# A change to a kernel

A Trainium2 kernel in Tile. Each change is traced through the code before it is run; then its result is given, and at the end why.

## The reference

~~~python
import numpy as np
def setup_inputs():
    batch, seq, dim = 32, 512, 1024
    return {
        "x": np.random.randn(batch, seq, dim).astype(np.float32),
    }
def reference(x: np.ndarray) -> np.ndarray:
    relu_x = np.maximum(x, 0)
    return np.sum(relu_x, axis=-1).astype(np.float32)
import numpy as _np_drawn
_drawn = setup_inputs
def setup_inputs():
    _np_drawn.random.seed(223192317)
    return _drawn()
~~~

## The kernel

This version passes the check below.

~~~python
import concourse.bass as bass
import concourse.tile as tile
from concourse import mybir
F32 = mybir.dt.float32
RELU = mybir.ActivationFunctionType.Relu
MAX, ADD = mybir.AluOpType.max, mybir.AluOpType.add
P = 128
ROWS = 16
NBUF = 3
TWO = [[16], [16], [8, 8], [8, 8], [8, 8], [7, 7], []]
ACT = [0, 0, 0, 0, 0, 2, 8]
DVE = [0, 0, 0, 0, 0, 0, 8]
TAIL = [8, 4]
HEAD, MIDDLE = 254, 518
LAST_DVE, LAST_ACT = 252, 151
MIDDLE_ACT, END_ACT = 214, 321
EARLY = 1
def kernel_body(tc: tile.TileContext, x: bass.AP, out: bass.AP):
    nc = tc.nc
    sems = Semaphores(tc)
    tc.close()
    tc.compile()
    nc.cur_bb = nc.bb_map[tc.start_bb_name]
    body = nc.cur_bb.bb.instructions
    ends = list(body)
    body.clear()
    n_stores = relu_sum(nc, sems, x, out)
    body.extend(ends)
    nc.cur_bb = nc.bb_map[tc.start_bb_name + "_end"]
    nc.cur_bb.bb.instructions.clear()
    nums = sorted(s.num for s in (*sems.loads, sems.act, sems.dve))
    cleared = range(nums[0], nums[-1] + 1)
    assert len(cleared) == len(nums)
    nc.sync.sem_clear(cleared)
    nc.sync.wait_ge(sems.stored, 16 * n_stores).then_inc(sems.stored, -16 * n_stores)
    open_without_barrier(tc, EARLY)
class Semaphores:
    def __init__(self, tc: tile.TileContext):
        n = len(TWO) + len(TAIL) + 4
        self.loads = [tc.alloc_semaphore(f"load{i}") for i in range(n)]
        self.act = tc.alloc_semaphore("act")
        self.dve = tc.alloc_semaphore("dve")
        self.end = self.loads[-1]
        self.stored = tc.alloc_semaphore("stored")
def relu_sum(nc, sems: Semaphores, x: bass.AP, out: bass.AP):
    x_flat = x.flatten_outer_dims()
    N, D = x_flat.shape
    NT = N // P
    NB = len(TWO)
    assert N == P * NT == P * ROWS * (NB + 1)
    assert sum(TAIL) == ROWS - 4
    assert HEAD + MIDDLE + LAST_DVE == D and HEAD == 2 + LAST_DVE
    bufs = [nc.alloc_sbuf_tensor(f"io{i}", [P, ROWS, D], F32) for i in range(NBUF)]
    res = nc.alloc_sbuf_tensor("res", [P, NT], F32)
    n_last = LAST_DVE + LAST_ACT
    last = nc.alloc_sbuf_tensor("last", [P, 2 + n_last + 2], F32)
    N1 = P * ROWS
    xf = x_flat[:N1].rearrange("(p m) d -> p m d", p=P)
    xv = x_flat[N1:].rearrange("(p m) d -> p m d", p=P)
    o_flat = out.rearrange("b s -> (b s)")
    of = o_flat[:N1].rearrange("(p m) -> p m", p=P)
    ov = o_flat[N1:].rearrange("(p m) -> p m", p=P)
    def rows(m, n):
        if m < ROWS:
            return xf[:, m : m + n, :]
        return xv[:, m - ROWS : m - ROWS + n, :]
    def sums(m, n):
        if m < ROWS:
            return of[:, m : m + n], res[:, m : m + n]
        return ov[:, m - ROWS : m - ROWS + n], res[:, m : m + n]
    n_load = n_act = n_dve = n_store = 0
    def load(dst, src, after=None):
        nonlocal n_load
        dma = nc.sync.dma_start(out=dst, in_=src)
        if after:
            dma.wait_op(sems.dve, after[1], "sem-ge")
        dma.then_inc(sems.loads[n_load], 16)
        n_load += 1
        return sems.loads[n_load - 1]
    def store(m, n, act, sem, count):
        nonlocal n_store
        dst, src = sums(m, n)
        if act:
            nc.sync.wait_ge(sems.act, act)
        nc.sync.dma_start(out=dst, in_=src).wait_op(sem, count, "sem-ge").then_inc(
            sems.stored, 16
        )
        n_store += 1
    def act_part(ap, accum_out, after):
        nc.scalar.activation(out=ap, in_=ap, func=RELU, accum_out=accum_out).wait_op(
            *after, "sem-ge"
        ).then_inc(sems.end, 1)
    def dve_part(ap, accum_out, after):
        i = nc.vector.tensor_scalar(
            out=ap,
            in0=ap,
            scalar1=0.0,
            scalar2=None,
            op0=MAX,
            op1=ADD,
            accum_out=accum_out,
        )
        if after is not None:
            i.wait_op(*after, "sem-ge")
        i.then_inc(sems.end, 1)
    def clamp(ap, loaded):
        nonlocal n_act
        if n_act == 0:
            nc.scalar.preload_act_table(RELU).wait_op(loaded, 16, "sem-ge")
            loaded = None
        i = nc.scalar.activation(out=ap, in_=ap, func=RELU)
        if loaded is not None:
            i.wait_op(loaded, 16, "sem-ge")
        i.then_inc(sems.act, 1)
        n_act += 1
    def total(ap, m, n):
        nonlocal n_dve
        nc.vector.tensor_reduce(
            out=res[:, m : m + n], in_=ap, axis=mybir.AxisListType.X, op=ADD
        ).wait_op(sems.act, n_act, "sem-ge").then_inc(sems.dve, 1)
        n_dve += 1
    def act_row(ap, accum_out, loaded):
        nonlocal n_act
        i = nc.scalar.activation(out=ap, in_=ap, func=RELU, accum_out=accum_out)
        if loaded is not None:
            i.wait_op(loaded, 16, "sem-ge")
        i.then_inc(sems.act, 1)
        n_act += 1
    def dve_row(ap, accum_out, loaded):
        nonlocal n_dve
        i = nc.vector.tensor_scalar(
            out=ap,
            in0=ap,
            scalar1=0.0,
            scalar2=None,
            op0=MAX,
            op1=ADD,
            accum_out=accum_out,
        )
        if loaded is not None:
            i.wait_op(loaded, 16, "sem-ge")
        i.then_inc(sems.dve, 1)
        n_dve += 1
    freed = []
    m = 0
    for j in range(NB):
        buf = bufs[j % NBUF]
        loaded = load(buf[:, :, :], rows(m, ROWS), j >= NBUF and freed[j - NBUF])
        c = 0
        act_waits = dve_waits = loaded
        for n in TWO[j]:
            clamp(buf[:, c : c + n, :], act_waits)
            total(buf[:, c : c + n, :], m + c, n)
            act_waits = None
            c += n
        for _ in range(ACT[j]):
            act_row(buf[:, c, :], res[:, m + c : m + c + 1], act_waits)
            act_waits = None
            c += 1
        for _ in range(DVE[j]):
            dve_row(buf[:, c, :], res[:, m + c : m + c + 1], dve_waits)
            dve_waits = None
            c += 1
        assert c == ROWS
        freed.append((n_act, n_dve))
        m += ROWS
    buf = bufs[NB % NBUF]
    c = 0
    for n in TAIL:
        loaded = load(
            buf[:, c : c + n, :], rows(m, n), None if c else freed[NB - NBUF]
        )
        for i in range(n):
            if i % 2 == 0 or (n == 8 and i == 7):
                act_row(buf[:, c, :], res[:, m : m + 1], loaded if i == 0 else None)
            else:
                dve_row(buf[:, c, :], res[:, m : m + 1], loaded if i == 1 else None)
            c += 1
            m += 1
    flat = buf[:, :, :].rearrange("p c d -> p (c d)")
    src = rows(m, 4).rearrange("p c d -> p (c d)")
    at = c * D
    head = 2 * D + HEAD
    middle = head + MIDDLE
    end = middle + n_last
    loaded = load(flat[:, at : at + head], src[:, :head])
    act_row(buf[:, c, :], res[:, m : m + 1], loaded)
    sums_act = n_act
    dve_row(buf[:, c + 1, :], res[:, m + 1 : m + 2], loaded)
    sums_dve = n_dve
    clamped = flat[:, at + 2 * D : at + head]
    nc.gpsimd.tensor_scalar(
        out=clamped, in0=clamped, scalar1=0.0, scalar2=None, op0=MAX
    ).wait_op(loaded, 16, "sem-ge").then_inc(sems.end, 1)
    for lo, hi, n, first, second in (
        (end, 4 * D, END_ACT, 2 + n_last, 3 + n_last),
        (head, middle, MIDDLE_ACT, 0, 1),
    ):
        loaded = load(flat[:, at + lo : at + hi], src[:, lo:hi])
        act_part(flat[:, at + lo : at + lo + n], last[:, first : first + 1], (loaded, 16))
        dve_part(flat[:, at + lo + n : at + hi], last[:, second : second + 1], (loaded, 16))
    loaded = load(last[:, 2 : 2 + n_last], src[:, middle:end])
    assert loaded is sems.end
    store(0, ROWS, freed[0][0], sems.dve, freed[0][1])
    store(ROWS, NT - ROWS - 2, sums_act, sems.dve, sums_dve)
    all_there = (sems.end, 16 + 5)
    nc.vector.scalar_tensor_tensor(
        out=clamped,
        in0=last[:, : 2 + LAST_DVE],
        scalar=0.0,
        in1=clamped,
        op0=MAX,
        op1=ADD,
        accum_out=res[:, NT - 2 : NT - 1],
    ).wait_op(*all_there, "sem-ge").then_inc(sems.end, 1)
    act_part(last[:, 2 + LAST_DVE :], res[:, NT - 1 : NT], all_there)
    store(NT - 2, 2, 0, sems.end, 16 + 5 + 2)
    return n_store
def open_without_barrier(tc: tile.TileContext, n_loads: int):
    SP = mybir.EngineType.SP
    blocks = tc.nc.main_func.blocks
    opening = blocks[0].instructions
    body = next(b for b in blocks if b.name == tc.start_bb_name).instructions
    for i in list(opening):
        if isinstance(i, (mybir.InstDrain, mybir.InstEventSemaphore)):
            opening.remove(i)
    loads = [i for i in body if i.engine == SP][:n_loads]
    for i in loads:
        assert isinstance(i, mybir.InstDMACopy)
        body.remove(i)
    at = next(n for n, i in enumerate(opening) if i.engine == SP)
    opening[at:at] = loads
_INS = ['x']
_OUTS = [((32, 512), 'float32')]
def kernel(**inputs):
    import numpy as _np
    import concourse.bacc as _bacc
    import concourse.tile as _tile
    from concourse import mybir as _mybir
    from concourse.bass_utils import run_bass_kernel_spmd as _run
    nc = _bacc.Bacc("TRN2", target_bir_lowering=False, num_devices=1)
    arrays, args = {}, []
    for name in _INS:
        a = _np.ascontiguousarray(inputs[name])
        if a.dtype.kind in "iu":
            a = a.astype(_np.int64)
        arrays[f"in_{name}_dram"] = a
        args.append(nc.dram_tensor(f"in_{name}_dram", a.shape, _mybir.dt.from_np(a.dtype), kind="ExternalInput").ap())
    for i, (shape, dtype) in enumerate(_OUTS):
        dt = _mybir.dt.from_np(_np.dtype(dtype))
        args.append(nc.dram_tensor(f"out_{i}_dram", shape, dt, kind="ExternalOutput").ap())
    with _tile.TileContext(nc) as tc:
        kernel_body(tc, *args)
    r = _run(nc, [arrays], core_ids=[0])
    got = tuple(r.results[0][f"out_{i}_dram"] for i in range(len(_OUTS)))
    return got[0]
~~~

## The check

Each version is built for the chip and then run in the instruction-level simulator with its race detector on. The run must end, and the outputs must be finite and agree with the reference within bounds. A version can fail by a data race, a semaphore race, a deadlock, NaN or inf, wrong values, a read of memory that it has not written, or a refusal by the build. The simulator fills memory that was never written with NaN and refuses most reads of bytes that still belong to an earlier tile. Tile gives a tile its slot at its first write; tiles of one tag take their slots in the order in which the code first writes them, while other ready work may be reordered; a deadlock over slots is found when the kernel is built.

## Change 1, to the kernel above

~~~diff
--- before.py
+++ after.py
@@ -11,9 +11,11 @@
 ACT = [0, 0, 0, 0, 0, 2, 8]
 DVE = [0, 0, 0, 0, 0, 0, 8]
 TAIL = [8, 4]
-HEAD, MIDDLE = 254, 518
-LAST_DVE, LAST_ACT = 252, 151
-MIDDLE_ACT, END_ACT = 214, 321
+HEAD = 254
+HEAD_ACT = 516
+FIRST, FIRST_ACT = 573, 240
+LAST_ACT = 180
+BLOCK = 32
 EARLY = 1
 def kernel_body(tc: tile.TileContext, x: bass.AP, out: bass.AP):
     nc = tc.nc
@@ -28,7 +30,7 @@
     body.extend(ends)
     nc.cur_bb = nc.bb_map[tc.start_bb_name + "_end"]
     nc.cur_bb.bb.instructions.clear()
-    nums = sorted(s.num for s in (*sems.loads, sems.act, sems.dve))
+    nums = sorted(s.num for s in (*sems.loads, sems.act, sems.dve, sems.pool))
     cleared = range(nums[0], nums[-1] + 1)
     assert len(cleared) == len(nums)
     nc.sync.sem_clear(cleared)
@@ -40,6 +42,7 @@
         self.loads = [tc.alloc_semaphore(f"load{i}") for i in range(n)]
         self.act = tc.alloc_semaphore("act")
         self.dve = tc.alloc_semaphore("dve")
+        self.pool = tc.alloc_semaphore("pool")
         self.end = self.loads[-1]
         self.stored = tc.alloc_semaphore("stored")
 def relu_sum(nc, sems: Semaphores, x: bass.AP, out: bass.AP):
@@ -49,17 +52,24 @@
     NB = len(TWO)
     assert N == P * NT == P * ROWS * (NB + 1)
     assert sum(TAIL) == ROWS - 4
-    assert HEAD + MIDDLE + LAST_DVE == D and HEAD == 2 + LAST_DVE
+    assert HEAD + HEAD + HEAD_ACT == D
     bufs = [nc.alloc_sbuf_tensor(f"io{i}", [P, ROWS, D], F32) for i in range(NBUF)]
     res = nc.alloc_sbuf_tensor("res", [P, NT], F32)
-    n_last = LAST_DVE + LAST_ACT
-    last = nc.alloc_sbuf_tensor("last", [P, 2 + n_last + 2], F32)
+    n_last = D - FIRST
+    split = nc.alloc_sbuf_tensor("split", [P, FIRST], F32)
+    last = nc.alloc_sbuf_tensor("last", [P, 2 + n_last], F32)
+    halves = nc.alloc_sbuf_tensor("halves", [P, 4], F32)
+    column = nc.alloc_sbuf_tensor("column", [P, BLOCK], F32)
+    across = nc.alloc_sbuf_tensor("across", [P, BLOCK], F32)
     N1 = P * ROWS
     xf = x_flat[:N1].rearrange("(p m) d -> p m d", p=P)
-    xv = x_flat[N1:].rearrange("(p m) d -> p m d", p=P)
+    N2 = N - P
+    xv = x_flat[N1:N2].rearrange("(p m) d -> p m d", p=P)
+    xl = x_flat[N2:]
     o_flat = out.rearrange("b s -> (b s)")
     of = o_flat[:N1].rearrange("(p m) -> p m", p=P)
-    ov = o_flat[N1:].rearrange("(p m) -> p m", p=P)
+    ov = o_flat[N1:N2].rearrange("(p m) -> p m", p=P)
+    ol = o_flat[N2:].rearrange("(b i) -> b i", i=BLOCK)
     def rows(m, n):
         if m < ROWS:
             return xf[:, m : m + n, :]
@@ -86,23 +96,6 @@
             sems.stored, 16
         )
         n_store += 1
-    def act_part(ap, accum_out, after):
-        nc.scalar.activation(out=ap, in_=ap, func=RELU, accum_out=accum_out).wait_op(
-            *after, "sem-ge"
-        ).then_inc(sems.end, 1)
-    def dve_part(ap, accum_out, after):
-        i = nc.vector.tensor_scalar(
-            out=ap,
-            in0=ap,
-            scalar1=0.0,
-            scalar2=None,
-            op0=MAX,
-            op1=ADD,
-            accum_out=accum_out,
-        )
-        if after is not None:
-            i.wait_op(*after, "sem-ge")
-        i.then_inc(sems.end, 1)
     def clamp(ap, loaded):
         nonlocal n_act
         if n_act == 0:
@@ -141,6 +134,7 @@
             i.wait_op(loaded, 16, "sem-ge")
         i.then_inc(sems.dve, 1)
         n_dve += 1
+    nc.gpsimd.memset(column[:, :], 0.0).then_inc(sems.pool, 1)
     freed = []
     m = 0
     for j in range(NB):
@@ -178,43 +172,66 @@
             c += 1
             m += 1
     flat = buf[:, :, :].rearrange("p c d -> p (c d)")
-    src = rows(m, 4).rearrange("p c d -> p (c d)")
+    src = rows(m, 3).rearrange("p c d -> p (c d)")
     at = c * D
     head = 2 * D + HEAD
-    middle = head + MIDDLE
-    end = middle + n_last
+    end = 3 * D
     loaded = load(flat[:, at : at + head], src[:, :head])
     act_row(buf[:, c, :], res[:, m : m + 1], loaded)
-    sums_act = n_act
     dve_row(buf[:, c + 1, :], res[:, m + 1 : m + 2], loaded)
-    sums_dve = n_dve
     clamped = flat[:, at + 2 * D : at + head]
     nc.gpsimd.tensor_scalar(
         out=clamped, in0=clamped, scalar1=0.0, scalar2=None, op0=MAX
-    ).wait_op(loaded, 16, "sem-ge").then_inc(sems.end, 1)
-    for lo, hi, n, first, second in (
-        (end, 4 * D, END_ACT, 2 + n_last, 3 + n_last),
-        (head, middle, MIDDLE_ACT, 0, 1),
-    ):
-        loaded = load(flat[:, at + lo : at + hi], src[:, lo:hi])
-        act_part(flat[:, at + lo : at + lo + n], last[:, first : first + 1], (loaded, 16))
-        dve_part(flat[:, at + lo + n : at + hi], last[:, second : second + 1], (loaded, 16))
-    loaded = load(last[:, 2 : 2 + n_last], src[:, middle:end])
-    assert loaded is sems.end
-    store(0, ROWS, freed[0][0], sems.dve, freed[0][1])
-    store(ROWS, NT - ROWS - 2, sums_act, sems.dve, sums_dve)
-    all_there = (sems.end, 16 + 5)
+    ).wait_op(loaded, 16, "sem-ge").then_inc(sems.pool, 1)
+    loaded = load(flat[:, at + head : at + end], src[:, head:end])
+    act_row(flat[:, at + head + HEAD : at + end], halves[:, 1:2], loaded)
+    raw = flat[:, at + head : at + head + HEAD]
+    nc.vector.wait_ge(sems.pool, 2)
     nc.vector.scalar_tensor_tensor(
         out=clamped,
-        in0=last[:, : 2 + LAST_DVE],
+        in0=raw,
         scalar=0.0,
         in1=clamped,
         op0=MAX,
         op1=ADD,
-        accum_out=res[:, NT - 2 : NT - 1],
-    ).wait_op(*all_there, "sem-ge").then_inc(sems.end, 1)
-    act_part(last[:, 2 + LAST_DVE :], res[:, NT - 1 : NT], all_there)
-    store(NT - 2, 2, 0, sems.end, 16 + 5 + 2)
+        accum_out=halves[:, 0:1],
+    ).wait_op(loaded, 16, "sem-ge").then_inc(sems.dve, 1)
+    n_dve += 1
+    nc.gpsimd.wait_ge(sems.act, n_act)
+    nc.gpsimd.tensor_tensor(
+        out=res[:, m + 2 : m + 3], in0=halves[:, 0:1], in1=halves[:, 1:2], op=ADD
+    ).wait_op(sems.dve, n_dve, "sem-ge").then_inc(sems.pool, 1)
+    loaded = load(split[:, :], xl[:, :FIRST])
+    act_row(split[:, :FIRST_ACT], last[:, 0:1], loaded)
+    dve_row(split[:, FIRST_ACT:], last[:, 1:2], loaded)
+    loaded = load(last[:, 2:], xl[:, FIRST:])
+    assert loaded is sems.end
+    store(0, ROWS, freed[0][0], sems.dve, freed[0][1])
+    store(ROWS, NT - ROWS - 1, 0, sems.pool, 3)
+    cut = 2 + n_last - LAST_ACT
+    nc.scalar.activation(
+        out=last[:, cut:], in_=last[:, cut:], func=RELU, accum_out=halves[:, 2:3]
+    ).wait_op(loaded, 16, "sem-ge").then_inc(sems.act, 1)
+    n_act += 1
+    nc.vector.wait_ge(sems.act, n_act - 1)
+    nc.vector.tensor_scalar(
+        out=last[:, :cut],
+        in0=last[:, :cut],
+        scalar1=0.0,
+        scalar2=None,
+        op0=MAX,
+        op1=ADD,
+        accum_out=halves[:, 3:4],
+    ).wait_op(loaded, 16, "sem-ge")
+    nc.vector.tensor_tensor(
+        out=column[:, 0:1], in0=halves[:, 2:3], in1=halves[:, 3:4], op=ADD
+    ).wait_op(sems.act, n_act, "sem-ge")
+    nc.vector.transpose(out=across[:, :], in_=column[:, :]).then_inc(sems.dve, 1)
+    n_dve += 1
+    nc.sync.dma_start(out=ol, in_=across[::BLOCK, :]).wait_op(
+        sems.dve, n_dve, "sem-ge"
+    ).then_inc(sems.stored, 16)
+    n_store += 1
     return n_store
 def open_without_barrier(tc: tile.TileContext, n_loads: int):
     SP = mybir.EngineType.SP
~~~

### Trace

1. The hunks, in order.
- Constants: `HEAD_ACT = 516`, `FIRST = 573`, `FIRST_ACT = 240`, `LAST_ACT = 180`, `BLOCK = 32`; the `MIDDLE` and `END` constants go.
- `sems.pool` joins the cleared range.
- `sems.pool` is allocated after `dve`.
- New SBUF tensors `split` [128, 573], `halves` [128, 4], `column` and `across` [128, 32]; `last` becomes [128, 453]; `xv` and `ov` lose the final 128 rows to `xl` and `ol`.
- `act_part` and `dve_part` go, with their increments of `sems.end`.
- A GpSimd `memset` of `column` increments `pool`.
- The tail is rewritten: three rows through `buf`, the rows of `xl` through `split` and `last`, a Vector transpose, a new final store; the `all_there` wait goes.

2. Build-time checks. 254 + 254 + 516 = 1024. Loads: 7 + 2 in the loops, then head, rest, `split`, `last`, 13 in all; `n` = 7 + 2 + 4 = 13, so `loaded is sems.end` holds. The semaphores `loads`, `act`, `dve`, `pool` are allocated in a row, so the range is contiguous. SBUF per partition: 196608 + 512 + 2292 + 1812 + 16 + 128 + 128 = 201496 bytes, over 11 KiB below 208 KiB.

3. Indices. N = 16384, N1 = 2048, N2 = 16256, so `xv` has 14208 / 128 = 111 rows per partition. After the tail loop m = 112 + 12 = 124 and c = 12. `rows(124, 3)` is `xv[:, 108:111]`, in range. `at + end` = 12288 + 3072 = 15360, inside 16384. `store(ROWS, 111, ...)` moves `res[:, 16:127]` to `ov[:, 0:111]`. Column 127 of `res` is neither written nor read.

4. Counters. `n_act`: 10 clamps + 10 rows = 20, tail 5 + 2 gives 27, row 124 gives 28, the `halves[:, 1:2]` row 29, `split` 30, `last[:, cut:]` 31. `n_dve`: 10 + 8 = 18, tail 3 + 2 gives 23, row 125 gives 24, `scalar_tensor_tensor` 25, `split` 26, the transpose 27. `pool`: memset 1, clamp 2, add 3. Every wait below asks for a value that is reached, and none waits, directly or through other engines, on a later instruction of its own queue, so no cycle forms.

5. Row 126. Does Vector read `clamped` before GpSimd writes it? `nc.vector.wait_ge(sems.pool, 2)` needs both the memset and the clamp; the third increment depends on `dve` 25 and cannot come earlier. `raw` is covered by `.wait_op(loaded, 16, ...)`. Columns 0:254 are `clamped`, 254:508 are `raw`, 508:1024 go to Scalar, disjoint and complete. The GpSimd add reads `halves[:, 0:1]` after `dve` ≥ 25 and `halves[:, 1:2]` after `act` ≥ 29. All its operands are SBUF, which GpSimd may touch.

6. The second store has `act` = 0 and waits on `pool` ≥ 3 alone. Does that cover `res[:, 16:127]`? The third increment follows `act` ≥ 29 and `dve` ≥ 25. Each counter has one incrementing engine and every writer of those columns increments it, so these values include all Scalar and Vector writers; column 126 is written by the add itself. The store is covered.

7. Who writes `last` before it is read? cut = 2 + 451 − 180 = 273. `last[:, 0:1]` comes from `act_row(split[:, :FIRST_ACT], ...)`, `act` 30. `last[:, 1:2]` comes from `dve_row(split[:, FIRST_ACT:], last[:, 1:2], loaded)`, `dve` 26. `last[:, 2:]` comes from the DMA on `sems.end`. Scalar reads `last[:, 273:]` after `sems.end` ≥ 16, which closes that side. Vector reads `last[:, :273]` after `nc.vector.wait_ge(sems.act, n_act - 1)`, `act` ≥ 30, and after `sems.end` ≥ 16. These close column 0 and columns 2:273.

8. Column 1 remains. The writer is the Vector instruction directly in front of the reader; between them stands only `wait_ge(sems.act, 30)`, which the sequencer handles. Is either wait downstream of `dve` 26? `act` 30 depends on the `split` load and Scalar's earlier work, not on `dve` 26. The `last` load is called with `after=None`, and the loads ahead of it on its queue wait for `dve` 8 at most. No instruction waits on `dve` ≥ 26 at all. In the earlier code `dve_part` incremented `sems.end` and the reader waited on `all_there` = 16 + 5, which counted the Vector writer of `last[:, 1:2]`; that wait left with the removed block. The Trainium skill, "VectorE: DVE Perf Modes", states that the drain after a Vector op does not make a read-after-write on the same engine safe, and that a semaphore or an intervening Vector op is what removes the stale read. Neither is present. The write of `last[:, 1:2]` and its read are unordered.

9. The next neighbours on Vector. The `tensor_scalar` on `last[:, :cut]` writes `accum_out=halves[:, 3:4]` and carries no `then_inc`. The following `tensor_tensor` reads `in1=halves[:, 3:4]` with only `.wait_op(sems.act, n_act, ...)`, `act` ≥ 31, which covers `halves[:, 2:3]` and is not downstream of the Vector writer. That is a second unordered pair. The `tensor_tensor` writes `column[:, 0:1]` with no increment, and `nc.vector.transpose(out=across[:, :], in_=column[:, :])` reads it with no wait: a third pair of the same kind.

10. `column` against the memset. The Vector queue passed `pool` ≥ 2 before the write to `column[:, 0:1]`, so the memset has completed; columns 1:32 hold zeros and the transpose reads no unwritten bytes.

11. The final store. The same page of the Trainium skill says the Vector transpose works on independent 32×32 blocks. So `across[32b, i]` = `column[32b + i, 0]`, and `across[::BLOCK, :]` yields partitions 0, 32, 64, 96, shape [4, 32], matching `ol[b, i]` = output row N2 + 32b + i. The partition step is on dim 0. The Trainium skill does not say whether the builder accepts a step of 32 there, so no finding rests on it. The DMA waits on `dve` ≥ 27, the transpose's own increment. The sums are right in value: the two partial sums in `last[:, 0:2]` are non-negative and pass the `MAX` with 0 unchanged.

12. The closing clear. `sem_clear` follows the store that waited on `pool` ≥ 3 and the store that waited on `dve` ≥ 27. The transpose stands behind Vector's waits on `act` ≥ 31 and `sems.end`; GpSimd's waits precede `pool` 3. All increments and waits on the cleared range come first. `n_store` = 3, so `stored` is awaited at 48, which three DMAs supply.

13. Weighing. Shapes, counts, space and cross-engine waits hold. Three read-after-write pairs on Vector have no semaphore path on any schedule: `last[:, 1:2]` first, then `halves[:, 3:4]`, then `column[:, 0:1]`. A refusal of the stepped DMA source would come earlier but is not supported by the printed lines. The forecast is a data race, reported first at the `tensor_scalar` that reads `last[:, :cut]`.

Verdict before the run: it fails with a data race (chance of passing: 14 in 100).

### Result

The version failed with a data race.

~~~text
RaceCondition: Single-core race (core 0)
READ(last) without proper synchronization with prior op WRITE(last) which is DVE instruction #26, but this READ is only synchronized with DVE instructions through #8.
Prior Instruction I-158 : DVE TensorScalarPtr wait:S[load11]>=16 out=[dt.float32@split_set+240:[[573, 128], [1, 333]], dt.float32@last_set+1:[[453, 128], [1, 1]]] in=[dt.float32@split_set+240:[[573, 128], [1, 333]], 0] op0=AluOpType.max reverse0=False op1=AluOpType.add reverse1=False apply_transpose=False is_tensor_scalar_addr=False is_scalar_tensor_tensor=False is_tensor_tensor_scan=False negate_second_output=False  update:S[dve]++1
Current Instruction I-165 : DVE TensorScalarPtr wait:S[load12]>=16 out=[dt.float32@last_set:[[453, 128], [1, 273]], dt.float32@halves_set+3:[[4, 128], [1, 1]]] in=[dt.float32@last_set:[[453, 128], [1, 273]], 0] op0=AluOpType.max reverse0=False op1=AluOpType.add reverse1=False apply_transpose=False is_tensor_scalar_addr=False is_scalar_tensor_tensor=False is_tensor_tensor_scan=False negate_second_output=False 
~~~

## Trying a fix

Step 8 found this pair: I-158, the DVE instruction #26 in the message, writes `last+1`, and I-165 reads 273 columns with only `S[load12]>=16` attached, synchronized through #8. Steps 9 and 10's neighbours `halves[:, 3:4]` and `column[:, 0:1]` need completion waits on `dve` too.

~~~diff
--- before.py
+++ after.py
@@ -215,4 +215,5 @@
     n_act += 1
     nc.vector.wait_ge(sems.act, n_act - 1)
+    nc.vector.wait_ge(sems.dve, n_dve)
     nc.vector.tensor_scalar(
         out=last[:, :cut],
@@ -223,9 +224,14 @@
         op1=ADD,
         accum_out=halves[:, 3:4],
-    ).wait_op(loaded, 16, "sem-ge")
+    ).wait_op(loaded, 16, "sem-ge").then_inc(sems.dve, 1)
+    n_dve += 1
+    nc.vector.wait_ge(sems.dve, n_dve)
     nc.vector.tensor_tensor(
         out=column[:, 0:1], in0=halves[:, 2:3], in1=halves[:, 3:4], op=ADD
-    ).wait_op(sems.act, n_act, "sem-ge")
-    nc.vector.transpose(out=across[:, :], in_=column[:, :]).then_inc(sems.dve, 1)
+    ).wait_op(sems.act, n_act, "sem-ge").then_inc(sems.dve, 1)
+    n_dve += 1
+    nc.vector.transpose(out=across[:, :], in_=column[:, :]).wait_op(
+        sems.dve, n_dve, "sem-ge"
+    ).then_inc(sems.dve, 1)
     n_dve += 1
     nc.sync.dma_start(out=ol, in_=across[::BLOCK, :]).wait_op(
~~~

Vector now waits for `dve` 26, 27 and 28 before its three dependent reads; each count comes from an earlier Vector instruction, so no cycle forms. The transpose raises `dve` to 29, and the final store follows `n_dve` to 29, ahead of the clear. No space is added. The remaining risk is a fault hidden behind the first, chiefly in the transpose or the stepped source `across[::BLOCK, :]`. A pass is likely. Chance of passing: 88 in 100.

The patched version passed the check.

The run confirms the three added waits, the higher counts and the closing clear together; no run tested them singly, and the patched version was not run on a chip. The patch cures the fault and keeps the whole change, giving up only the overlap of consecutive Vector instructions at these reads. The cause's "Steps 9 and 10's neighbours" is false: step 9 names both pairs, and step 10 finds the memset ordered.

## Why change 1 failed

The deciding rule, which the message bears out: for the race detector, program order on Vector does not order a read after a write; that takes a wait or an explicit drain. The Trainium skill, "VectorE: DVE Perf Modes", agrees that program order is not enough. Before the change, `all_there` = 16 + 5 counted the `dve_part` that wrote this column.

A chip may be exposed too: that page measured stale reads between consecutive Vector ops on trn2, though not in this exact form, so column 1 might be summed stale if both waits clear early (inferred, not run).

The trace in hindsight. Step 8 decided it: it named the writer, the reader and the lost `all_there` wait, and the message confirms the pair. Its sentence that no instruction waits on `dve` ≥ 26 at all is false as written: the final store waits on `dve` ≥ 27, as step 11 says. That wait comes after the read, so it does not order the pair.

The doubt of steps 11 and 13 is settled for the build: `across[::BLOCK, :]` was accepted, and the patched version's values agree in the simulator, which says nothing of the chip. The pairs of step 9, on `halves[:, 3:4]` and `column[:, 0:1]`, were not reported because the run stopped earlier; as separate failures they are not run, though the patched version puts a `dve` wait on each. The clear of step 12 was not reached in the failing run; the patched version passed with it, the transpose's count now 29.

To carry over. When a hand-synchronised change removes a collective wait such as `all_there` or chains new Vector ops, list each writer of the bytes a Vector op reads, `accum_out` columns included, and confirm that a wait or an explicit drain covers the writers on Vector itself, and that a wait covers those on other engines.
